# A change to a kernel

A Trainium2 kernel in Tile. Each change is traced through the code before it is run; then its result is given, and at the end why.

## The inputs

From the reference program:

~~~python
D_MODEL = 1024
BATCH = 1
SEQ = 512
DEPTH = 2
N_META = 16
CHUNK = 64
N_PAD = CHUNK - N_META
GDN_HEADS = D_MODEL // 128
GDN_DK = 128
GDN_DV = 128
GDN_QK = GDN_HEADS * GDN_DK
GDN_V = GDN_HEADS * GDN_DV
CONV_K = 5
CONV_DIM = 2 * GDN_QK + GDN_V
RET_HEADS = D_MODEL // 256
RET_DK = 256
RET_DV = 512
RET_QK = RET_HEADS * RET_DK
RET_V = RET_HEADS * RET_DV
ROPE_BASE = 10000.0
FFN_HIDDEN = -(-8 * D_MODEL // (3 * 256)) * 256
SPLIT_SIZES = (CONV_DIM, GDN_V, 2 * GDN_HEADS, 2 * GDN_HEADS, RET_QK, RET_QK, RET_V, RET_V, D_MODEL, D_MODEL)
N_IN = CONV_DIM + GDN_V + 4 * GDN_HEADS + 2 * RET_QK + 2 * RET_V + 2 * D_MODEL
EPS = 1e-6
kernel_name = "hybrid_gdn_retention_encoder"
_drawn_inputs = setup_inputs
def setup_inputs(seed: int = 0) -> dict:
    key = jax.random.key(seed)
    ks = jax.random.split(key, 20)
    f32 = jnp.float32
    def dense(k, shape, fan_in):
        return jax.random.normal(k, shape, f32) * (fan_in ** -0.5)
    def gain(k, shape):
        return 1.0 + 0.02 * jax.random.normal(k, shape, f32)
    x = jax.random.normal(ks[0], (BATCH, SEQ, D_MODEL), f32)
    meta_tokens = jax.random.normal(ks[1], (N_META, D_MODEL), f32)
    norm_mix = gain(ks[2], (DEPTH, D_MODEL))
    w_in = dense(ks[3], (DEPTH, D_MODEL, N_IN), D_MODEL)
    conv_w = dense(ks[4], (DEPTH, CONV_K, CONV_DIM), CONV_K)
    gdn_a_log = jnp.log(jax.random.uniform(ks[5], (DEPTH, 2, GDN_HEADS), f32, 1.0, 16.0))
    dt = jnp.exp(jax.random.uniform(ks[6], (DEPTH, 2, GDN_HEADS), f32, math.log(1e-3), math.log(1e-1)))
    gdn_dt_bias = dt + jnp.log(-jnp.expm1(-dt))
    gdn_norm = gain(ks[7], (DEPTH, GDN_DV))
    base_logit = jnp.log(2.0 ** (5.0 + jnp.arange(RET_HEADS, dtype=f32)) - 1.0)
    ret_decay_logit = base_logit + 0.1 * jax.random.normal(ks[8], (DEPTH, 2, RET_HEADS), f32)
    w_up_a = dense(ks[9], (DEPTH, GDN_V, D_MODEL), GDN_V)
    w_up_b = dense(ks[10], (DEPTH, RET_V, D_MODEL), RET_V)
    w_out = dense(ks[11], (DEPTH, D_MODEL, D_MODEL), D_MODEL)
    norm_ffn = gain(ks[12], (DEPTH, D_MODEL))
    w_ffn_in = dense(ks[13], (DEPTH, D_MODEL, 2 * FFN_HIDDEN), D_MODEL)
    w_ffn_out = dense(ks[14], (DEPTH, FFN_HIDDEN, D_MODEL), FFN_HIDDEN)
    norm_final = gain(ks[15], (D_MODEL,))
    return {"x": x, "meta_tokens": meta_tokens, "norm_mix": norm_mix, "w_in": w_in, "conv_w": conv_w,
            "gdn_a_log": gdn_a_log, "gdn_dt_bias": gdn_dt_bias, "gdn_norm": gdn_norm,
            "ret_decay_logit": ret_decay_logit, "w_up_a": w_up_a, "w_up_b": w_up_b, "w_out": w_out,
            "norm_ffn": norm_ffn, "w_ffn_in": w_ffn_in, "w_ffn_out": w_ffn_out, "norm_final": norm_final}
def setup_inputs(seed=0):
    import zlib
    import numpy as np
    out = dict(_drawn_inputs(seed))
    spreads = {}
    factors = {'gdn_norm': 5.774, 'norm_ffn': 2.815, 'norm_final': 2.862}
    for name, (base, spread) in spreads.items():
        noise = np.random.default_rng([zlib.crc32(name.encode()), seed]).standard_normal(out[name].shape)
        drawn = base * np.exp(spread * noise) if base else spread * noise
        out[name] = __import__('jax').numpy.asarray(drawn.astype(out[name].dtype))
    for name, factor in factors.items():
        out[name] = (out[name] * factor).astype(out[name].dtype)
    return out
~~~

## The kernel

This version passes the check below.

~~~python
from contextlib import ExitStack
import numpy as np
import concourse.bass as bass
import concourse.tile as tile
from concourse import mybir
from concourse._compat import with_exitstack
F32 = mybir.dt.float32
F32R = mybir.dt.float32r
AF = mybir.ActivationFunctionType
ALU = mybir.AluOpType
AX = mybir.AxisListType
PSUM = bass.MemoryType.PSUM
DRAM = bass.MemoryType.DRAM
P = 128
D = 1024
KT = D // P
NM = 16
SEQ = 512
L = NM + SEQ
NC = 4
NCH = NC + 1
DEPTH = 2
H = 8
RH = 4
DV = 512
FFN = 2816
FT = FFN // P
EPS = 1e-6
SW = L + 400
NA = 80.0
NB = 100.0
NL = 75.0
GF = 2
VERB = False
DC = 'sync'
DS = 'sync'
DL = 'gpsimd'
UB = 5
TB = 4
TCKW = dict(schedule_with_timeline_sim=True)
PRI = 300
WB = (2, 3)
C_Z, C_AB, C_QB, C_KB, C_VB, C_GB, C_GA, C_GT = 3072, 4096, 4128, 5152, 6176, 8224, 10272, 11296
def host_constants():
    j = np.arange(P)[:, None]
    i = np.arange(P)[None, :]
    f = np.float32
    big = f(-30000.0)
    blk = j // 32
    half = 64
    inv = 10000.0 ** (-np.arange(P, dtype=np.float64) / P)
    ang = inv[:, None] * np.arange(L, dtype=np.float64)[None, :]
    rel = (np.arange(SW)[None, :] - 400) - j
    cols = {
        "ident": np.eye(P),
        "ones": np.ones((P, P)),
        "triF": (j <= i) * 1.0,
        "triB": (j >= i) * 1.0,
        "maskF": np.where(i >= j, 0.0, big),
        "maskB": np.where(i <= j, 0.0, big),
        "lvF": ((j // half == i // half) & (blk % 2 == 1) & ((i // 32) % 2 == 0)) * 1.0,
        "lvB": ((j // half == i // half) & (blk % 2 == 0) & ((i // 32) % 2 == 1)) * 1.0,
        "bm": (blk == np.arange(4)[None, :]) * 1.0,
        "cos": np.cos(ang),
        "sin": np.sin(ang),
        "rel": rel,
    }
    off, n = {}, 0
    for k, v in cols.items():
        off[k] = (n, v.shape[1])
        n += v.shape[1]
    a = np.concatenate([np.asarray(v, f) for v in cols.values()], axis=1)
    return np.ascontiguousarray(a), off
CONST, COFF = host_constants()
def bc(ap, shape):
    return ap.to_broadcast(shape)
@with_exitstack
def trunk(ctx: ExitStack, tc: tile.TileContext, x, meta, norm_mix, w_in, conv_w, a_log, dt_bias, gdn_norm,
          ret_logit, w_up_a, w_up_b, w_out, norm_ffn, w_ffn_in, w_ffn_out, norm_final, constd, out):
    nc = tc.nc
    cp = ctx.enter_context(tc.tile_pool(name="cp", bufs=1))
    dp = ctx.enter_context(tc.tile_pool(name="dp", bufs=1, space=DRAM))
    wp = ctx.enter_context(tc.tile_pool(name="wp", bufs=2))
    xp = ctx.enter_context(tc.tile_pool(name="xp", bufs=1))
    tp = ctx.enter_context(tc.tile_pool(name="tp", bufs=TB))
    pmm = ctx.enter_context(tc.tile_pool(name="pmm", bufs=2, space=PSUM))
    pmx = ctx.enter_context(tc.tile_pool(name="pmx", bufs=2, space=PSUM))
    pmc = ctx.enter_context(tc.tile_pool(name="pmc", bufs=4, space=PSUM))
    def mm(o, l, r, start=True, stop=True):
        nc.tensor.matmul(o, lhsT=l, rhs=r, start=start, stop=stop)
    def stt(o, a, s, b, op0, op1, eng=None):
        (eng or nc.vector).scalar_tensor_tensor(out=o, in0=a, scalar=s, in1=b, op0=op0, op1=op1)
    def tt(o, a, b, op, eng=None):
        (eng or nc.vector).tensor_tensor(out=o, in0=a, in1=b, op=op)
    def ts(o, a, s, op, eng=None, s2=None, op2=None):
        kw = {} if op2 is None else {"op1": op2}
        (eng or nc.vector).tensor_scalar(out=o, in0=a, scalar1=s, scalar2=s2, op0=op, **kw)
    def act(o, a, f, **kw):
        nc.scalar.activation(o, a, f, **kw)
    def tmp(name="t"):
        return tp.tile([P, L + 4], F32, name=name, tag="t")
    def ctmp(name="u"):
        return tp.tile([P, L + 4], F32, name=name, tag="u", bufs=UB)
    def pt(name="px"):
        return pmx.tile([P, 512], F32, name=name, tag="mx")
    def ct(name="pc"):
        return pmc.tile([P, 512], F32, name=name, tag="mc")
    MUL, ADD, SUB, MIN = ALU.mult, ALU.add, ALU.subtract, ALU.min
    cst = {}
    for k in ("ident", "ones", "triF", "triB", "maskF", "maskB", "lvF", "lvB", "bm", "cos", "sin"):
        o, n = COFF[k]
        cst[k] = cp.tile([P, n], F32, name="c_" + k)
        nc.sync.dma_start(cst[k], constd[:, o:o + n])
    ident, ones = cst["ident"], cst["ones"]
    biasc = cp.tile([P, 4], F32, name="biasc")
    nc.vector.memset(biasc[:, 0:1], EPS)
    nc.vector.memset(biasc[:, 1:2], 4 * 256 * EPS)
    nc.vector.memset(biasc[:, 2:3], 4 * 128 * EPS * 4 * EPS)
    cw = cp.tile([P, DEPTH, 120], F32, name="cw")
    for l in range(DEPTH):
        raw = tp.tile([120, P], F32, name="cwr", tag="t")
        nc.sync.dma_start(raw, conv_w[l].rearrange("t (i p) -> (t i) p", p=P))
        ps = pt()
        nc.tensor.transpose(ps[:, :120], raw, ident[:120, :120])
        nc.vector.tensor_copy(cw[:, l, :], ps[:, :120])
    gain = cp.tile([P, 42], F32, name="gain")
    raw = tp.tile([42, P], F32, name="gr", tag="t")
    nc.sync.dma_start(raw[0:16, :], norm_mix.rearrange("l (i p) -> (l i) p", p=P))
    nc.sync.dma_start(raw[16:32, :], norm_ffn.rearrange("l (i p) -> (l i) p", p=P))
    nc.sync.dma_start(raw[32:40, :], norm_final.rearrange("(i p) -> i p", p=P))
    nc.sync.dma_start(raw[40:42, :], gdn_norm)
    ps = pt()
    nc.tensor.transpose(ps[:, :42], raw, ident[:42, :42])
    nc.vector.tensor_copy(gain, ps[:, :42])
    prm = cp.tile([P, 80], F32, name="prm")
    nc.sync.dma_start(prm[:, 0:32], a_log.rearrange("l d h -> (l d h)").partition_broadcast(P))
    nc.sync.dma_start(prm[:, 32:64], dt_bias.rearrange("l d h -> (l d h)").partition_broadcast(P))
    nc.sync.dma_start(prm[:, 64:80], ret_logit.rearrange("l d h -> (l d h)").partition_broadcast(P))
    def softplus(o, z, n):
        t = [tp.tile([P, 80], F32, name=f"sp{q}", tag="u", bufs=UB)[:, :n] for q in range(4)]
        y, s, s2, q = t
        act(y, z, AF.Abs)
        act(y, y, AF.Exp, scale=-1.0)
        ts(s, y, 2.0, ADD)
        nc.vector.reciprocal(s, s)
        tt(s, s, y, MUL)
        tt(s2, s, s, MUL)
        ts(q, s2, 1.0 / 15.0, MUL)
        for k in (13, 11, 9, 7, 5, 3):
            stt(q, q, 1.0 / k, s2, ADD, MUL)
        stt(q, q, 1.0, s, ADD, MUL)
        ts(s, z, 0.0, ALU.max)
        stt(o, q, 2.0, s, MUL, ADD)
    nea = cp.tile([P, 32], F32, name="nea")
    act(nea, prm[:, 0:32], AF.Exp)
    ts(nea, nea, -1.0, MUL)
    lg = cp.tile([P, 16], F32, name="lg")
    ts(lg, prm[:, 64:80], -1.0, MUL)
    softplus(lg, lg, 16)
    lgn = cp.tile([P, 16], F32, name="lgn")
    nc.vector.tensor_copy(lgn, lg)
    ts(lg, lg, -1.0, MUL)
    hd = dp.tile([KT, P, L], F32, name="hd")
    def split(hi, lo, src):
        nc.scalar.copy(hi, src)
        tt(lo, src, hi.bitcast(F32), SUB)
    def weights(src, c0, kt=8):
        with tc.high_priority(offset=PRI):
            raw = wp.tile([P, 8, P], F32, name="wraw", tag="wraw", bufs=WB[0])
            nc.sync.dma_start(raw[:, :kt], src[:, c0:c0 + P].rearrange("(k p) c -> p k c", p=P))
            hi = wp.tile([P, 8, P], F32R, name="whi", tag="whi", bufs=WB[1])
            lo = wp.tile([P, 8, P], F32R, name="wlo", tag="wlo", bufs=WB[1])
            split(hi[:, :kt], lo[:, :kt], raw[:, :kt])
        return hi, lo
    def mm3(ps, w, xh, xl, kt, n0, n, first=True, last=True, k0=0):
        hi, lo = w
        for k in range(kt):
            a, b = xh(k0 + k)[:, n0:n0 + n], xl(k0 + k)[:, n0:n0 + n]
            mm(ps[:, :n], hi[:, k, :], a, start=first and k == 0, stop=False)
            mm(ps[:, :n], hi[:, k, :], b, start=False, stop=False)
            mm(ps[:, :n], lo[:, k, :], a, start=False, stop=last and k == kt - 1)
    FULL = [(0, 264), (264, 264)]
    TAIL = [(NM, 512)]
    def rsqrt(dst, src, scale, bias):
        act(dst, src, AF.Ln, scale=scale, bias=bias)
        act(dst, dst, AF.Exp, scale=-0.5)
    def norm(hs, g0, halves):
        t0 = halves[0][0]
        accs = tmp("nacc")
        for i in range(KT):
            sq = accs if i == 0 else tmp("nsq")
            act(sq[:, t0:L], hs[i][:, t0:L], AF.Square)
            if i:
                tt(accs[:, t0:L], accs[:, t0:L], sq[:, t0:L], ADD)
        rs = tmp("nrs")
        for n0, n in halves:
            ps = pt("nps")
            mm(ps[:, :n], ones, accs[:, n0:n0 + n])
            rsqrt(rs[:, n0:n0 + n], ps[:, :n], 1.0 / D, biasc[:, 0:1])
        xh, xl = [], []
        for i in range(KT):
            xn = tmp("nxn")
            stt(xn[:, t0:L], hs[i][:, t0:L], gain[:, g0 + i:g0 + i + 1], rs[:, t0:L], MUL, MUL)
            a = xp.tile([P, L], F32R, name="xh", tag="xh", bufs=8)
            b = xp.tile([P, L], F32R, name="xl", tag="xl", bufs=8)
            split(a[:, t0:L], b[:, t0:L], xn[:, t0:L])
            xh.append(a)
            xl.append(b)
        return xh, xl
    with tc.tile_pool(name="ip", bufs=1) as ip:
        xt = ip.tile([P, NC, D], F32, name="xt")
        nc.sync.dma_start(xt, x[0].rearrange("(c p) d -> p c d", p=P))
        mt = ip.tile([NM, D], F32, name="mt")
        nc.sync.dma_start(mt, meta)
        hs = []
        for i in range(KT):
            h = ip.tile([P, L], F32, name="h0", tag="h0", bufs=8)
            ps = pt()
            for c in range(NC):
                nc.tensor.transpose(ps[:, c * P:(c + 1) * P], xt[:, c, i * P:(i + 1) * P], ident)
            nc.vector.tensor_copy(h[:, NM:L], ps)
            ps = pt()
            nc.tensor.transpose(ps[:, 0:NM], mt[:, i * P:(i + 1) * P], ident[:NM, :NM])
            nc.scalar.copy(h[:, 0:NM], ps[:, 0:NM])
            nc.sync.dma_start(hd[i], h)
            hs.append(h)
        xn = norm(hs, 0, FULL)
    for l in range(DEPTH):
        xn = layer(tc, nc, locals(), l, xn)
def layer(tc, nc, env, l, xn):
    (x, cp, dp, wp, xp, tp, mm, stt, tt, ts, act, tmp, ctmp, pt, ct, pmm, cst, ident, ones, biasc, cw, gain, prm, softplus,
     nea, lg, lgn, hd, split, weights, mm3, FULL, TAIL, rsqrt, norm, constd, out, w_in, w_up_a, w_up_b, w_out,
     w_ffn_in, w_ffn_out, MUL, ADD, SUB, MIN) = (env[k] for k in (
        "x", "cp", "dp", "wp", "xp", "tp", "mm", "stt", "tt", "ts", "act", "tmp", "ctmp", "pt", "ct", "pmm", "cst", "ident", "ones",
        "biasc", "cw", "gain", "prm", "softplus", "nea", "lg", "lgn", "hd", "split", "weights", "mm3", "FULL", "TAIL",
        "rsqrt", "norm", "constd", "out", "w_in", "w_up_a", "w_up_b", "w_out", "w_ffn_in", "w_ffn_out",
        "MUL", "ADD", "SUB", "MIN"))
    last = l == DEPTH - 1
    tail = TAIL if last else FULL
    t0 = NM if last else 0
    W = w_in[l]
    def acc(tiles):
        return lambda k: tiles[k]
    def project(src, c0, nt, xs, halves, consume, kts=(8,)):
        xh, xl = xs
        for t in range(nt):
            pss = [pmm.tile([P, 512], F32, name="mmps", tag="mm") for _ in halves]
            k0 = 0
            for j, kt in enumerate(kts):
                w = weights(src[k0 * P:(k0 + kt) * P], c0 + t * P, kt)
                for (n0, n), ps in zip(halves, pss):
                    mm3(ps, w, acc(xh), acc(xl), kt, n0, n, first=j == 0, last=j == len(kts) - 1, k0=k0)
                k0 += kt
            for (n0, n), ps in zip(halves, pss):
                consume(t, n0, n, ps[:, :n])
    od_a = dp.tile([H, P, L], F32, name="od_a", tag="od_a", bufs=2)
    od_b = dp.tile([16, P, L], F32, name="od_b", tag="od_b", bufs=2)
    zd = dp.tile([H, P, L], F32, name="zd", tag="zd", bufs=2)
    gd = dp.tile([16, P, L], F32, name="gd", tag="gd", bufs=2)
    msd = dp.tile([12, L], F32, name="msd", tag="msd", bufs=2)
    rsd = dp.tile([12, L], F32, name="rsd", tag="rsd", bufs=2)
    mixctx = ExitStack()
    sp = mixctx.enter_context(tc.tile_pool(name=f"sp{l}", bufs=1))
    gp = mixctx.enter_context(tc.tile_pool(name=f"gp{l}", bufs=2))
    rp = mixctx.enter_context(tc.tile_pool(name=f"rp{l}", bufs=1))
    g = sp.tile([P, 80], F32, name="g")
    beta = sp.tile([P, 2, NCH, H], F32, name="beta")
    gc = sp.tile([P, 2, NCH, H], F32, name="gc")
    gt = sp.tile([P, 2, NCH, H], F32, name="gt")
    negc = sp.tile([P, 2, NCH, H], F32, name="negc")
    sS = sp.tile([P, 2, NCH, H], F32, name="sS")
    eS = sp.tile([P, 2, NCH, H], F32, name="eS")
    grow = dp.tile([16, L], F32, name="grow", tag="grow", bufs=2)
    def scalars():
        ab = ctmp("ab")
        def consume(t, n0, n, ps):
            nc.vector.tensor_copy(ab[0:32, n0:n0 + n], ps[0:32])
        project(W, C_AB, 1, xn, FULL, consume)
        ps = ct("abt")
        for c in range(NC):
            nc.tensor.transpose(ps[:, c * 32:(c + 1) * 32], ab[0:32, NM + c * P:NM + (c + 1) * P], ident[:32, :32])
        nc.tensor.transpose(ps[0:NM, P:P + 32], ab[0:32, 0:NM], ident[:32, :32])
        abt = tp.tile([P, NCH, 2, 16], F32, name="abt", tag="t")
        nc.vector.memset(abt[:, NC], 0.0)
        nc.vector.tensor_copy(abt[:, 0:NC].rearrange("p c s h -> p (c s h)"), ps[:, 0:P])
        nc.vector.tensor_copy(abt[0:NM, NC].rearrange("p s h -> p (s h)"), ps[0:NM, P:P + 32])
        z = tp.tile([P, 80], F32, name="zz", tag="t")
        tt(z.rearrange("p (c h) -> p c h", c=NCH), abt[:, :, 0, :],
           bc(prm[:, 32 + 16 * l:48 + 16 * l].unsqueeze(1), [P, NCH, 16]), ADD)
        softplus(g, z, 80)
        g3 = g.rearrange("p (c h) -> p c h", c=NCH)
        tt(g3, g3, bc(nea[:, 16 * l:16 * l + 16].unsqueeze(1), [P, NCH, 16]), MUL)
        bsrc = abt[:, :, 1, :].rearrange("p c (d h) -> p d c h", d=2)
        for d in range(2):
            act(beta[:, d], bsrc[:, d], AF.Tanh, scale=0.5)
        ts(beta, beta, 0.5, MUL, s2=0.5, op2=ADD)
        g4 = g.rearrange("p (c d h) -> p d c h", c=NCH, d=2)
        ps = ct("gcps")
        tri = (cst["triF"], cst["triB"])
        for d in range(2):
            mm(ps[:, d * 32:(d + 1) * 32], tri[d], g4[:, d, 0:NC])
            mm(ps[:, 64 + d * 40:64 + d * 40 + 32], ones, g4[:, d, 0:NC])
            mm(ps[:, 64 + d * 40 + 32:64 + d * 40 + 40], ones[0:NM, :], g4[0:NM, d, NC])
            mm(ps[0:NM, 144 + d * 8:152 + d * 8], tri[d][0:NM, 0:NM], g4[0:NM, d, NC])
        nc.vector.memset(gc[:, :, NC], 0.0)
        nc.vector.tensor_copy(gc[:, :, 0:NC], ps[:, 0:64].rearrange("p (d c h) -> p d c h", d=2, c=NC))
        nc.vector.tensor_copy(gc[0:NM, :, NC], ps[0:NM, 144:160].rearrange("p (d h) -> p d h", d=2))
        nc.vector.tensor_copy(gt.rearrange("p d c h -> p (d c h)"), ps[:, 64:144])
        act(negc, gc, AF.Exp)
        ts(negc, negc, -1.0, MUL)
        tt(sS, gt, gc, SUB)
        act(sS, sS, AF.Exp)
        act(eS, gt, AF.Exp)
        for d in range(2):
            ps = ct("grps")
            nc.tensor.transpose(ps[0:32, 0:P], gc[:, d, 0:NC], ident)
            nc.tensor.transpose(ps[0:8, P:P + NM], gc[0:NM, d, NC], ident[:NM, :NM])
            gr = tp.tile([32, P + NM], F32, name="gr", tag="u", bufs=UB)
            nc.vector.tensor_copy(gr[:, 0:P], ps[0:32, 0:P])
            nc.vector.tensor_copy(gr[0:8, P:], ps[0:8, P:P + NM])
            for c in range(NC):
                getattr(nc, DC).dma_start(grow[d * 8:d * 8 + 8, NM + c * P:NM + (c + 1) * P], gr[c * 8:c * 8 + 8, 0:P])
            getattr(nc, DC).dma_start(grow[d * 8:d * 8 + 8, 0:NM], gr[0:8, P:])
    def tok(c):
        return (NM + c * P, P) if c < NC else (0, NM)
    def gdn_front(h, st):
        hh = h % 2
        qk = gp.tile([P, 2, L], F32, name="qk", tag="qk", bufs=2)
        v2 = ctmp("v2")
        for s in range(3):
            xc = ctmp("xc")
            nc.gpsimd.memset(xc[:, 0:2], 0.0)
            nc.gpsimd.memset(xc[:, L + 2:L + 4], 0.0)
            def consume(t, n0, n, ps):
                nc.scalar.copy(xc[:, 2 + n0:2 + n0 + n], ps)
            yield from units(W, s * 1024 + h * P, 1, xn, FULL, consume)
            ac = ctmp("ac")
            i = s * 8 + h
            ts(ac[:, :L], xc[:, 0:L], cw[:, l, i:i + 1], MUL)
            for t in range(1, 5):
                stt(ac[:, :L], xc[:, t:t + L], cw[:, l, t * 24 + i:t * 24 + i + 1], ac[:, :L], MUL, ADD)
            th = xc[:, :L]
            act(th, ac[:, :L], AF.Tanh, scale=0.5)
            stt(qk[:, s] if s < 2 else v2[:, :L], th, 1.0, ac[:, :L], ADD, MUL)
        q, k = qk[:, 0], qk[:, 1]
        ktok = gp.tile([P, NCH, P], F32, name="ktok", tag="ktok", bufs=2)
        vtok = gp.tile([P, NCH, P], F32, name="vtok", tag="vtok", bufs=2)
        pm = ct("kvm")
        for s, (src, dst) in enumerate(((k, ktok), (v2, vtok))):
            ps = ct("kvt")
            for c in range(NC):
                n0, n = tok(c)
                nc.tensor.transpose(ps[:, c * P:(c + 1) * P], src[:, n0:n0 + n], ident)
            nc.tensor.transpose(pm[0:NM, s * P:(s + 1) * P], src[:, 0:NM], ident)
            nc.scalar.copy(dst[:, 0:NC].rearrange("p c d -> p (c d)"), ps)
        nc.vector.tensor_copy(ktok[0:NM, NC], pm[0:NM, 0:P])
        nc.vector.tensor_copy(vtok[0:NM, NC], pm[0:NM, P:2 * P])
        ssk = st["ssk"]
        sq = ctmp("ksq")
        tt(sq[:, 0:512], ktok[:, 0:NC].rearrange("p c d -> p (c d)"), ktok[:, 0:NC].rearrange("p c d -> p (c d)"), MUL)
        nc.vector.tensor_reduce(out=ssk[:, hh, 0:NC], in_=sq[:, 0:512].rearrange("p (c d) -> p c d", c=NC), op=ADD, axis=AX.X)
        tt(sq[0:NM, 0:P], ktok[0:NM, NC], ktok[0:NM, NC], MUL)
        nc.vector.tensor_reduce(out=ssk[0:NM, hh, NC:NCH], in_=sq[0:NM, 0:P], op=ADD, axis=AX.X)
        st[h] = dict(q=q, k=k, ktok=ktok, vtok=vtok)
    def gdn_products(h, st):
        s = st[h]
        hh = h % 2
        q, k = s["q"], s["k"]
        kk, kq, km = ct("kk"), ct("kq"), ct("km")
        for c in range(NCH):
            n0, n = tok(c)
            a = kk[:, c * P:(c + 1) * P] if c < NC else km[0:NM, 0:NM]
            b = kq[:, c * P:(c + 1) * P] if c < NC else km[0:NM, NM:2 * NM]
            mm(a, k[:, n0:n0 + n], k[:, n0:n0 + n])
            mm(b, k[:, n0:n0 + n], q[:, n0:n0 + n])
        yield 0.4
        s["gr"], s["N"], s["P"], s["Pm"] = [], [], [], []
        cn = st["cn"]
        for d in range(2):
            gr = gp.tile([P, L], F32, name="gcr", tag="gcr", bufs=4)
            getattr(nc, DC).dma_start(gr, grow[d * 8 + h:d * 8 + h + 1, :].partition_broadcast(P))
            dd = tp.tile([P, NC, P], F32, name="dd", tag="u", bufs=UB)
            dm = gp.tile([NM, NM], F32, name="dm", tag="dm", bufs=2)
            mk = cst["maskF"] if d == 0 else cst["maskB"]
            for c in range(NCH):
                n0, n = tok(c)
                o = dd[:, c] if c < NC else dm
                stt(o, gr[0:n, n0:n0 + n], gc[0:n, d, c, h:h + 1], mk[0:n, 0:n], SUB, MIN)
            act(dd, dd, AF.Exp)
            act(dm, dm, AF.Exp)
            yield 1.6
            N = gp.tile([P, NC, P], F32, name="N", tag="NQ", bufs=8)
            Nm = gp.tile([32, 32], F32, name="Nm", tag="Nm", bufs=4)
            nc.vector.memset(Nm, 0.0)
            Pt = gp.tile([P, NC, P], F32, name="P", tag="P", bufs=4)
            Pm = gp.tile([NM, NM], F32, name="Pm", tag="Pm", bufs=6)
            for c in range(NC):
                stt(N[:, c], kk[:, c * P:(c + 1) * P], cn[:, d, c, hh:hh + 1], dd[:, c], MUL, MUL)
            stt(Nm[0:NM, 0:NM], km[0:NM, 0:NM], cn[0:NM, d, NC, hh:hh + 1], dm, MUL, MUL)
            yield 1.3
            j = hh * 2 + d
            src, srcm = N, Nm
            if d == 1:
                src = tp.tile([P, NC, P], F32, name="NT", tag="u", bufs=UB)
                nc.vector.transpose(src.rearrange("p c d -> p (c d)"), N.rearrange("p c d -> p (c d)"))
                srcm = gp.tile([32, 32], F32, name="NmT", tag="NmT", bufs=2)
                nc.vector.transpose(srcm, Nm)
            nd = dp.tile([P, NC, P], F32, name="nd", tag="nd", bufs=8)
            getattr(nc, DC).dma_start(nd, src)
            w0 = st["w0"]
            for c in range(NC):
                base = nd[:, c, :]
                blocks = bass.AP(base.tensor, base.offset, [[32 * NC * P + 32, 4], [NC * P, 32], [1, 32]])
                getattr(nc, DC).dma_start(w0[j * 16 + c * 4:j * 16 + c * 4 + 4, :].rearrange("b (r i) -> b r i", r=32), blocks)
            ndm = dp.tile([32, 32], F32, name="ndm", tag="ndm", bufs=8)
            getattr(nc, DC).dma_start(ndm, srcm)
            getattr(nc, DC).dma_start(w0[64 + j:65 + j, :], ndm.rearrange("r i -> (r i)").unsqueeze(0))
            tt(Pt.rearrange("p c d -> p (c d)"), kq, dd.rearrange("p c d -> p (c d)"), MUL)
            tt(Pm, km[0:NM, NM:2 * NM], dm, MUL)
            s["gr"].append(gr)
            s["N"].append(N)
            s["P"].append(Pt)
            s["Pm"].append(Pm)
            yield 1.2
    def gdn_decayed(h, st):
        s = st[h]
        for d in range(2):
            gr = s["gr"][d]
            act(gr, gr, AF.Exp)
            tt(gr, gr, s["q"], MUL)
        for c in range(NCH):
            n = tok(c)[1]
            vt = s["vtok"][0:n, c]
            ts(vt, vt, st["nk"][0:n, c, h % 2:h % 2 + 1], MUL)
        yield 2.2
    def gdn_solve(st):
        w0 = st["w0"]
        w3 = w0.rearrange("p (r i) -> p r i", r=32)
        nc.gpsimd.memset(w0[:, 0:1024:33], 1.0)
        for q in range(30, 0, -1):
            n = 31 - q
            t = gp.tile([68, 256], F32, name="st", tag="st", bufs=2)[:, :q * n].rearrange("p (j i) -> p j i", j=q)
            tt(t, bc(w3[:, 0:q, q:q + 1], [68, q, n]), bc(w3[:, q:q + 1, q + 1:32], [68, q, n]), MUL)
            tt(w3[:, 0:q, q + 1:32], w3[:, 0:q, q + 1:32], t, ADD)
            if q % 2:
                yield 1.05
        xd = dp.tile([68, 1024], F32, name="xd", tag="xd", bufs=2)
        getattr(nc, DC).dma_start(xd, w0)
        st["xd"] = xd
        yield 4.0
    def gdn_levels(h, d, st):
        s = st[h]
        j = (h % 2) * 2 + d
        xd = st["xd"]
        N = s["N"][d]
        qc = gp.tile([P, NC, 32], F32, name="qc", tag="qc", bufs=4)
        base = xd[j * 16:j * 16 + 16, :]
        getattr(nc, DC).dma_start(qc, bass.AP(base.tensor, base.offset, [[32, P], [4096, NC], [1, 32]]))
        A = gp.tile([P, NC, P], F32, name="QT", tag="NQ", bufs=8)
        B = gp.tile([P, NC, P], F32, name="QT2", tag="NQ", bufs=8)
        for c in range(NC):
            tt(A[:, c].rearrange("p (b i) -> p b i", b=4), bc(qc[:, c].unsqueeze(1), [P, 4, 32]),
               bc(cst["bm"].unsqueeze(2), [P, 4, 32]), MUL)
        ps = ct("tq")
        for c in range(NC):
            nc.tensor.transpose(ps[:, c * P:(c + 1) * P], A[:, c], ident)
        nc.scalar.copy(B.rearrange("p c d -> p (c d)"), ps)
        yield 1.0
        Q, T = (A, B) if d == 0 else (B, A)
        fl = lambda a: a.rearrange("p c d -> p (c d)")
        lv = cst["lvF"] if d == 0 else cst["lvB"]
        ps = ct("lvy")
        for c in range(NC):
            mm(ps[:, c * P:(c + 1) * P], N[:, c], T[:, c])
        Y = tp.tile([P, NC, P], F32, name="Y", tag="u", bufs=UB)
        tt(Y, ps.rearrange("p (c d) -> p c d", c=NC), bc(lv.unsqueeze(1), [P, NC, P]), MUL)
        yield 0.8
        lo, hi = slice(0, 64), slice(64, 128)
        a, b = (lo, hi) if d == 0 else (hi, lo)
        p1, p2 = ct("lvt"), ct("lvq")
        for c in range(NC):
            mm(p1[a, c * 64:(c + 1) * 64], Q[a, c, a], Y[a, c, a])
            mm(p2[:, c * P:(c + 1) * P], Y[:, c], Q[:, c])
        tt(T[a, :, a], T[a, :, a], p1[a, 0:256].rearrange("p (c d) -> p c d", c=NC), ADD)
        tt(fl(Q), fl(Q), p2, ADD)
        yield 1.3
        ps = ct("l64")
        for c in range(NC):
            mm(ps[b, c * 64:(c + 1) * 64], N[a, c, b], T[a, c, a])
        Y2 = gp.tile([P, NC, 64], F32, name="Y2", tag="Y2", bufs=2)
        nc.scalar.copy(Y2[b], ps[b, 0:256].rearrange("p (c d) -> p c d", c=NC))
        yield 0.7
        ps = ct("l64b")
        for c in range(NC):
            mm(ps[a, c * 64:(c + 1) * 64], Y2[b, c], Q[b, c, b])
        nc.vector.tensor_copy(Q[a, :, b], ps[a, 0:256].rearrange("p (c d) -> p c d", c=NC))
        Qm = gp.tile([NM, NM], F32, name="Qm", tag="Qm", bufs=6)
        mb = xd[64 + j:65 + j, :]
        if d == 0:
            getattr(nc, DC).dma_start(Qm, bass.AP(mb.tensor, mb.offset, [[32, NM], [1, NM]]))
        else:
            with nc.allow_non_contiguous_dma(reason="16 x 16 block, transposed"):
                getattr(nc, DC).dma_start(Qm, bass.AP(mb.tensor, mb.offset, [[1, NM], [32, NM]]))
        s["Q%d" % d], s["Qm%d" % d] = Q, Qm
        yield 0.7
    ORDER = ([NC, 0, 1, 2, 3], [3, 2, 1, 0, NC])
    def gdn_scan(hs, st):
        S = {}
        begun = set()
        for step in range(NCH):
            combos = []
            for h in hs:
                for d in range(2):
                    c = ORDER[d][step]
                    dead = last and c == NC
                    end = step == NCH - 1
                    if not (end and dead):
                        combos.append((h, d, c, dead, end) + tok(c))
            rs, xs = {}, {}
            for h, d, c, dead, end, n0, n in combos:
                s = st[h]
                if (h, d) not in S:
                    rs[h, d] = s["vtok"][0:n, c]
                    continue
                ps = ct("ks")
                mm(ps[0:n, 0:P], s["k"][:, n0:n0 + n], S[h, d])
                r = gp.tile([P, P], F32, name="r", tag="r", bufs=4)[0:n]
                stt(r, ps[0:n, 0:P], negc[0:n, d, c, h:h + 1], s["vtok"][0:n, c], MUL, ADD)
                rs[h, d] = r
                yield 0.35
            for h, d, c, dead, end, n0, n in combos:
                s, hh = st[h], h % 2
                ps = ct("yy")
                Q = s["Q%d" % d][:, c] if c < NC else s["Qm%d" % d]
                mm(ps[0:n, 0:P], Q, rs[h, d])
                xx = gp.tile([P, 2, P], F32, name="xx", tag="xx", bufs=4)
                if not end:
                    act(xx[0:n, 1], ps[0:n, 0:P], AF.Copy, scale=st["cs"][0:n, d, c, hh:hh + 1])
                if not dead:
                    ts(xx[0:n, 0], ps[0:n, 0:P], st["cc"][0:n, d, c, hh:hh + 1], MUL)
                xs[h, d] = xx
                yield 0.5
            for h, d, c, dead, end, n0, n in combos:
                s, xx, prev = st[h], xs[h, d], S.get((h, d))
                if not end:
                    p2 = ct("sn")
                    mm(p2[:, 0:P], s["ktok"][0:n, c], xx[0:n, 1])
                    S2 = gp.tile([P, P], F32, name="S", tag="S", bufs=8)
                    if prev is None:
                        nc.vector.tensor_copy(S2, p2[:, 0:P])
                    else:
                        stt(S2, prev, eS[:, d, c, h:h + 1], p2[:, 0:P], MUL, ADD)
                    S[h, d] = S2
                if not dead:
                    po = ct("oo")
                    Pt = s["P"][d][:, c] if c < NC else s["Pm"][d]
                    if prev is not None:
                        mm(po[:, 0:n], prev, s["gr"][d][:, n0:n0 + n], stop=False)
                    mm(po[:, 0:n], xx[0:n, 0], Pt, start=prev is None)
                    o = s["o"][:, n0:n0 + n]
                    if (h, c) in begun:
                        tt(o, o, po[:, 0:n], ADD)
                    else:
                        nc.scalar.copy(o, po[:, 0:n])
                        begun.add((h, c))
                yield 0.6
    def mean_square(row, sq, scale, bias):
        ms = ctmp("ms")[0:1]
        for n0, n in tail:
            ps = ct("oms")
            mm(ps[0:1, :n], ones[:, 0:1], sq[:, n0:n0 + n])
            ts(ms[:, n0:n0 + n], ps[0:1, :n], scale, MUL, s2=bias, op2=ADD)
        getattr(nc, DS).dma_start(msd[row:row + 1, t0:L], ms[:, t0:L])
    def gdn_out(h, st):
        s = st[h]
        o, q = s["o"], s["q"]
        getattr(nc, DS).dma_start(od_a[h, :, t0:L], o[:, t0:L])
        sq, q2 = ctmp("osq"), ctmp("q2")
        act(sq[:, t0:L], o[:, t0:L], AF.Square)
        act(q2[:, t0:L], q[:, t0:L], AF.Square)
        stt(sq[:, t0:L], q2[:, t0:L], 128.0 * 128.0 * EPS, sq[:, t0:L], MUL, ADD)
        yield 1.0
        mean_square(h, sq, 4.0 / 128.0, 4 * 128 * EPS * 4 * EPS)
        yield 1.0
    def gated(dst):
        def consume(t, n0, n, ps):
            th = tp.tile([P, 512], F32, name="gth", tag="th", bufs=2)
            act(th[:, :n], ps, AF.Tanh, scale=0.5)
            stt(dst[:, n0:n0 + n], th[:, :n], 1.0, ps, ADD, MUL)
        return consume
    def gdn_begin(gi, st):
        hs = (2 * gi, 2 * gi + 1)
        st["ssk"] = gp.tile([P, 2, NCH], F32, name="ssk", tag="ssk")
        nc.vector.memset(st["ssk"], 0.0)
        st["w0"] = gp.tile([68, 1024], F32, name="w0", tag="w0", bufs=1)
        for h in hs:
            yield from gdn_front(h, st)
            st[h]["o"] = gp.tile([P, L], F32, name="oacc", tag="oacc", bufs=2)
            if gi == 0 and h == 0:
                scalars()
    def gdn_chain(gi, st):
        hs = (2 * gi, 2 * gi + 1)
        nk = gp.tile([P, NCH, 2], F32, name="nk", tag="nk")
        ssv = st["ssk"].rearrange("p h c -> p c h")
        rk = gp.tile([P, NCH, 2], F32, name="rk", tag="rk")
        ts(rk, ssv, 4 * EPS, ADD)
        act(nk, rk, AF.Ln)
        act(nk, nk, AF.Exp, scale=0.5)
        ts(nk, nk, 0.5, MUL)
        nc.vector.reciprocal(rk, rk)
        cc = gp.tile([P, 2, NCH, 2], F32, name="cc", tag="cc")
        cs = gp.tile([P, 2, NCH, 2], F32, name="cs", tag="cs")
        for d in range(2):
            tt(cc[:, d], beta[:, d, :, 2 * gi:2 * gi + 2], rk, MUL)
            tt(cs[:, d], cc[:, d], sS[:, d, :, 2 * gi:2 * gi + 2], MUL)
        cn = gp.tile([P, 2, NCH, 2], F32, name="cn", tag="cn")
        ts(cn, cc, -1.0, MUL)
        st.update(nk=nk, cc=cc, cs=cs, cn=cn)
        yield 1.0
        for h in hs:
            yield from gdn_products(h, st)
        for h in hs:
            yield from gdn_decayed(h, st)
        yield from gdn_solve(st)
        for h in hs:
            gens = [gdn_levels(h, d, st) for d in range(2)]
            for stage in range(5):
                for gen in gens:
                    yield next(gen)
            for gen in gens:
                gen.close()
        yield from gdn_scan(hs, st)
        for pair in zip(*[gdn_out(h, st) for h in hs]):
            yield sum(pair)
    def retention(h):
        strip = rp.tile([P, SW], F32, name="strip", tag="strip")
        o0 = COFF["rel"][0]
        nc.sync.dma_start(strip, constd[:, o0:o0 + SW])
        for a0 in (0, SW // 2):
            sl = slice(a0, a0 + SW // 2)
            u = tmp("su")[:, 0:SW // 2]
            ts(u, strip[:, sl], lgn[:, 8 * l + 4 + h:8 * l + 5 + h], MUL)
            stt(strip[:, sl], strip[:, sl], lg[:, 8 * l + h:8 * l + h + 1], u, MUL, MIN)
        act(strip, strip, AF.Exp)
        tt(strip[:, 400:400 + P], strip[:, 400:400 + P], ident, ADD)
        rot = []
        for s, (c0, hv) in enumerate(((C_QB, tail), (C_KB, FULL))):
            pre = [tmp("rp0"), tmp("rp1")]
            def consume(t, n0, n, ps):
                nc.scalar.copy(pre[t][:, n0:n0 + n], ps)
            yield from units(W, c0 + h * 256, 2, xn, hv, consume)
            r = rp.tile([P, 2, L], F32, name="rot", tag="rot", bufs=2)
            u = tmp("ru")
            sl = slice(hv[0][0], L)
            cos, sin = cst["cos"][:, sl], cst["sin"][:, sl]
            tt(r[:, 0, sl], pre[0][:, sl], cos, MUL)
            tt(u[:, sl], pre[1][:, sl], sin, MUL)
            tt(r[:, 0, sl], r[:, 0, sl], u[:, sl], SUB)
            u = tmp("ru")
            tt(r[:, 1, sl], pre[0][:, sl], sin, MUL)
            tt(u[:, sl], pre[1][:, sl], cos, MUL)
            tt(r[:, 1, sl], r[:, 1, sl], u[:, sl], ADD)
            rot.append(r)
        q, k = rot
        for hz in (2 * h, 2 * h + 1):
            z = tmp("z")
            yield from units(W, C_Z + hz * P, 1, xn, tail, gated(z))
            getattr(nc, DS).dma_start(zd[hz, :, t0:L], z[:, t0:L])
        pr = []
        for c in range(NCH):
            m0, m = tok(c)
            o = rp.tile([P, L], F32, name="pr", tag="pr", bufs=5)
            base = 400 - m0
            for n0, n in tail:
                ps = pt("rs")
                for e in range(2):
                    mm(ps[0:m, :n], k[:, e, m0:m0 + m], q[:, e, n0:n0 + n], start=e == 0, stop=e == 1)
                tt(o[0:m, n0:n0 + n], ps[0:m, :n], strip[0:m, base + n0:base + n0 + n], MUL)
            pr.append(o)
            yield 1.8
        sqa = rp.tile([P, L], F32, name="rsq", tag="rsq", bufs=1)
        for dv in range(4):
            vc = tmp("rvc")
            def consume(t, n0, n, ps):
                nc.scalar.copy(vc[:, n0:n0 + n], ps)
            yield from units(W, C_VB + h * DV + dv * P, 1, xn, FULL, consume)
            vt = rp.tile([P, NCH, P], F32, name="rv", tag="rv", bufs=2)
            ps = pt("rvt")
            for c in range(NC):
                n0, n = tok(c)
                nc.tensor.transpose(ps[:, c * P:(c + 1) * P], vc[:, n0:n0 + n], ident)
            nc.scalar.copy(vt[:, 0:NC], ps.rearrange("p (c d) -> p c d", c=NC))
            pm = pt("rvm")
            nc.tensor.transpose(pm[0:NM, 0:P], vc[:, 0:NM], ident)
            nc.scalar.copy(vt[0:NM, NC], pm[0:NM, 0:P])
            gs = tmp("rg")
            yield from units(W, C_GB + h * DV + dv * P, 1, xn, tail, gated(gs))
            o = tmp("ro")
            sq = sqa if dv == 0 else tmp("rsq2")
            for n0, n in tail:
                ps = pt("rpv")
                for c in range(NCH):
                    m = tok(c)[1]
                    mm(ps[:, :n], vt[0:m, c], pr[c][0:m, n0:n0 + n], start=c == 0, stop=c == NCH - 1)
                act(sq[:, n0:n0 + n], ps[:, :n], AF.Square)
                tt(o[:, n0:n0 + n], ps[:, :n], gs[:, n0:n0 + n], MUL)
            getattr(nc, DS).dma_start(od_b[h * 4 + dv, :, t0:L], o[:, t0:L])
            if dv:
                tt(sqa[:, t0:L], sqa[:, t0:L], sq[:, t0:L], ADD)
            yield 4.5
        mean_square(H + h, sqa, 4.0 / DV, 4 * 256 * EPS)
    def merge_gates(i0, i1):
        for i in range(i0, i1):
            th = tmp("mg")
            def consume(t, n0, n, ps):
                act(th[:, n0:n0 + n], ps, AF.Tanh, scale=0.5)
            yield from units(W, C_GA + i * P, 1, xn, tail, consume)
            getattr(nc, DS).dma_start(gd[i, :, t0:L], th[:, t0:L])
    def units(src, c0, nt, xs, halves, consume):
        for t in range(nt):
            project(src, c0 + t * P, 1, xs, halves, lambda _, n0, n, ps: consume(t, n0, n, ps))
            yield 5.4
    def weave(a, na, b, nb):
        i = j = 0.0
        live = True
        for y in b:
            j += y
            while live and i * nb < j * na:
                x = next(a, None)
                live = x is not None
                i += x or 0.0
        for x in a:
            i += x
        if VERB and l == 0:
            print("weave", i, na, j, nb)
    for gi in range(4):
        st = {}
        weave(merge_gates(GF * gi, GF * gi + GF), GF * 5.4, gdn_begin(gi, st), 32.0)
        weave(gdn_chain(gi, st), NA, retention(gi), NB if gi < 3 else NL)
    mixctx.close()
    bpool = tc.tile_pool(name=f"bp{l}", bufs=1, reuse_waits="tile")
    bp = bpool.__enter__()
    def inverse_roots(r0, n):
        r = tp.tile([8, L], F32, name="ir", tag="u", bufs=UB)[0:n]
        getattr(nc, DL).dma_start(r[:, t0:L], msd[r0:r0 + n, t0:L])
        rsqrt(r[:, t0:L], r[:, t0:L], 1.0, 0.0)
        getattr(nc, DL).dma_start(rsd[r0:r0 + n, t0:L], r[:, t0:L])
    def spread(row):
        r = ctmp("rs")
        getattr(nc, DL).dma_start(r[:, t0:L], rsd[row:row + 1, t0:L].partition_broadcast(P))
        return r
    def split_tile(o):
        a = bp.tile([P, L], F32R, name="oh", tag="f", bufs=44)
        b = bp.tile([P, L], F32R, name="ol", tag="f", bufs=44)
        split(a[:, t0:L], b[:, t0:L], o[:, t0:L])
        return a, b
    def load_a():
        inverse_roots(0, 8)
        res = []
        for h in range(H):
            o, z, rs = tmp("lo"), ctmp("lz"), spread(h)
            getattr(nc, DL).dma_start(o[:, t0:L], od_a[h, :, t0:L])
            getattr(nc, DL).dma_start(z[:, t0:L], zd[h, :, t0:L])
            stt(o[:, t0:L], o[:, t0:L], gain[:, 40 + l:41 + l], rs[:, t0:L], MUL, MUL)
            tt(o[:, t0:L], o[:, t0:L], z[:, t0:L], MUL)
            res.append(split_tile(o))
        return [x[0] for x in res], [x[1] for x in res]
    def load_b():
        inverse_roots(8, 4)
        res = []
        for i in range(16):
            if i % 4 == 0:
                rs = spread(8 + i // 4)
            o = tmp("lo")
            getattr(nc, DL).dma_start(o[:, t0:L], od_b[i, :, t0:L])
            tt(o[:, t0:L], o[:, t0:L], rs[:, t0:L], MUL)
            res.append(split_tile(o))
        return [x[0] for x in res], [x[1] for x in res]
    oa = load_a()
    for _ in merge_gates(4 * GF, 16):
        pass
    ms = []
    for i in range(4):
        gts, mt = [], []
        for t in range(2):
            gt_ = tmp("ga")
            getattr(nc, DL).dma_start(gt_[:, t0:L], gd[2 * i + t, :, t0:L])
            gts.append(gt_)
            mt.append(bp.tile([P, L], F32, name="mrg", tag="mrg", bufs=8))
        def consume(t, n0, n, ps):
            stt(mt[t][:, n0:n0 + n], gts[t][:, n0:n0 + n], 1.0, ps, ADD, MUL)
        project(w_up_a[l], i * 256, 2, oa, tail, consume)
        ms += mt
    ob = load_b()
    mh, ml = [], []
    for i in range(8):
        gt_ = tmp("gb")
        getattr(nc, DL).dma_start(gt_[:, t0:L], gd[8 + i, :, t0:L])
        y = tmp("yb")
        def consume(t, n0, n, ps):
            stt(y[:, n0:n0 + n], gt_[:, n0:n0 + n], 1.0, ps, ADD, MUL)
        project(w_up_b[l], i * P, 1, ob, tail, consume, (8, 8))
        tt(y[:, t0:L], y[:, t0:L], ms[i][:, t0:L], ADD)
        a = xp.tile([P, L], F32R, name="xh", tag="xh", bufs=8)
        b = xp.tile([P, L], F32R, name="xl", tag="xl", bufs=8)
        split(a[:, t0:L], b[:, t0:L], y[:, t0:L])
        mh.append(a)
        ml.append(b)
    def residual(src, kts, xs, nxt):
        hs = []
        for i in range(8):
            h = tmp("hold")
            nc.sync.dma_start(h[:, t0:L], hd[i, :, t0:L])
            hn = bp.tile([P, L], F32, name="hn", tag="mrg", bufs=8)
            def consume(t, n0, n, ps):
                stt(hn[:, n0:n0 + n], ps, 0.5, h[:, n0:n0 + n], MUL, ADD)
            project(src, i * P, 1, xs, tail, consume, kts)
            if nxt:
                nc.sync.dma_start(hd[i, :, t0:L], hn[:, t0:L])
            hs.append(hn)
        return hs
    hs = residual(w_out[l], (8,), (mh, ml), True)
    x2 = norm(hs, 16 + 8 * l, tail)
    fh, fl_ = [], []
    for i in range(FT):
        gate = tmp("fg")
        project(w_ffn_in[l], i * P, 1, x2, tail, gated(gate))
        f = tmp("ff")
        def consume(t, n0, n, ps):
            tt(f[:, n0:n0 + n], gate[:, n0:n0 + n], ps, MUL)
        project(w_ffn_in[l], FFN + i * P, 1, x2, tail, consume)
        a, b = split_tile(f)
        fh.append(a)
        fl_.append(b)
    hs = residual(w_ffn_out[l], (8, 8, 6), (fh, fl_), not last)
    if not last:
        xn = norm(hs, 8 * (l + 1), FULL)
        bpool.__exit__(None, None, None)
        return xn
    accs = tmp("facc")
    for i in range(KT):
        sq = accs if i == 0 else tmp("fsq")
        act(sq[:, t0:L], hs[i][:, t0:L], AF.Square)
        if i:
            tt(accs[:, t0:L], accs[:, t0:L], sq[:, t0:L], ADD)
    rs = tmp("frs")
    ps = pt("fps")
    mm(ps, ones, accs[:, NM:L])
    rsqrt(rs[:, NM:L], ps, 1.0 / D, biasc[:, 0:1])
    fin = []
    for i in range(KT):
        stt(hs[i][:, t0:L], hs[i][:, t0:L], gain[:, 32 + i:33 + i], rs[:, t0:L], MUL, MUL)
    for c in range(NC):
        for j in range(2):
            ot = tp.tile([P, 512], F32, name="ot", tag="t")
            ps = pt("ops")
            for i in range(4):
                nc.tensor.transpose(ps[:, i * P:(i + 1) * P], hs[4 * j + i][:, NM + c * P:NM + (c + 1) * P], ident)
            (nc.scalar.copy if j else nc.vector.tensor_copy)(ot, ps)
            nc.sync.dma_start(out[0, c * P:(c + 1) * P, j * 512:(j + 1) * 512], ot)
    bpool.__exit__(None, None, None)
    return None
_INS = ["x", "meta_tokens", "norm_mix", "w_in", "conv_w", "gdn_a_log", "gdn_dt_bias", "gdn_norm", "ret_decay_logit",
        "w_up_a", "w_up_b", "w_out", "norm_ffn", "w_ffn_in", "w_ffn_out", "norm_final"]
def kernel(**inputs):
    import concourse.bacc as bacc
    from concourse.bass_utils import run_bass_kernel_spmd as run
    nc = bacc.Bacc("TRN2", target_bir_lowering=False, num_devices=1)
    arrays, args = {}, []
    given = [(n, np.ascontiguousarray(inputs[n])) for n in _INS] + [("const", CONST)]
    for name, a in given:
        arrays[f"in_{name}_dram"] = a
        args.append(nc.dram_tensor(f"in_{name}_dram", a.shape, mybir.dt.from_np(a.dtype), kind="ExternalInput").ap())
    args.append(nc.dram_tensor("out_0_dram", (1, SEQ, D), F32, kind="ExternalOutput").ap())
    with tile.TileContext(nc) as tc:
        trunk(tc, *args)
    r = run(nc, [arrays], core_ids=[0])
    return r.results[0]["out_0_dram"]
~~~

## The check

Each version is built for the chip and then run in the instruction-level simulator with its race detector on. The run must end, and the outputs must be finite and agree with the reference within bounds. A version can fail by a data race, a semaphore race, a deadlock, NaN or inf, wrong values, a read of memory that it has not written, or a refusal by the build. The simulator fills memory that was never written with NaN and refuses most reads of bytes that still belong to an earlier tile. Tile gives a tile its slot at its first write; tiles of one tag take their slots in the order in which the code first writes them, while other ready work may be reordered; a deadlock over slots is found when the kernel is built.

## Change 1, to the kernel above

~~~diff
--- before.py
+++ after.py
@@ -28,13 +28,13 @@
 EPS = 1e-6
 SW = L + 400
 NA = 80.0
-NB = 100.0
-NL = 75.0
+NB = 90.0
+FR = 0.9
 GF = 2
 VERB = False
 DC = 'sync'
 DS = 'sync'
-DL = 'gpsimd'
+DL = 'sync'
 UB = 5
 TB = 4
 TCKW = dict(schedule_with_timeline_sim=True)
@@ -261,8 +261,8 @@
     rsd = dp.tile([12, L], F32, name="rsd", tag="rsd", bufs=2)
     mixctx = ExitStack()
     sp = mixctx.enter_context(tc.tile_pool(name=f"sp{l}", bufs=1))
+    rp = mixctx.enter_context(tc.tile_pool(name=f"rp{l}", bufs=1))
     gp = mixctx.enter_context(tc.tile_pool(name=f"gp{l}", bufs=2))
-    rp = mixctx.enter_context(tc.tile_pool(name=f"rp{l}", bufs=1))
     g = sp.tile([P, 80], F32, name="g")
     beta = sp.tile([P, 2, NCH, H], F32, name="beta")
     gc = sp.tile([P, 2, NCH, H], F32, name="gc")
@@ -632,7 +632,7 @@
         yield from gdn_scan(hs, st)
         for pair in zip(*[gdn_out(h, st) for h in hs]):
             yield sum(pair)
-    def retention(h):
+    def retention(h, filler):
         strip = rp.tile([P, SW], F32, name="strip", tag="strip")
         o0 = COFF["rel"][0]
         nc.sync.dma_start(strip, constd[:, o0:o0 + SW])
@@ -662,10 +662,7 @@
             tt(r[:, 1, sl], r[:, 1, sl], u[:, sl], ADD)
             rot.append(r)
         q, k = rot
-        for hz in (2 * h, 2 * h + 1):
-            z = tmp("z")
-            yield from units(W, C_Z + hz * P, 1, xn, tail, gated(z))
-            getattr(nc, DS).dma_start(zd[hz, :, t0:L], z[:, t0:L])
+        yield from filler
         pr = []
         for c in range(NCH):
             m0, m = tok(c)
@@ -720,26 +717,49 @@
         for t in range(nt):
             project(src, c0 + t * P, 1, xs, halves, lambda _, n0, n, ps: consume(t, n0, n, ps))
             yield 5.4
+    def z_gates(h0, h1):
+        for h in range(h0, h1):
+            z = tmp("z")
+            yield from units(W, C_Z + h * P, 1, xn, tail, gated(z))
+            getattr(nc, DS).dma_start(zd[h, :, t0:L], z[:, t0:L])
     def weave(a, na, b, nb):
         i = j = 0.0
-        live = True
-        for y in b:
+        while j < nb:
+            y = next(b, None)
+            if y is None:
+                break
             j += y
-            while live and i * nb < j * na:
+            while a is not None and i * nb * FR < j * na:
                 x = next(a, None)
-                live = x is not None
-                i += x or 0.0
-        for x in a:
+                if x is None:
+                    a = None
+                    break
+                i += x
+        for x in a or ():
             i += x
         if VERB and l == 0:
             print("weave", i, na, j, nb)
+    def filling():
+        for h in range(3):
+            yield from retention(h, z_gates(2 * h, 2 * h + 2))
+        yield from z_gates(6, 8)
+        yield from merge_gates(4 * GF, 14)
+    fill = filling()
     for gi in range(4):
         st = {}
-        weave(merge_gates(GF * gi, GF * gi + GF), GF * 5.4, gdn_begin(gi, st), 32.0)
-        weave(gdn_chain(gi, st), NA, retention(gi), NB if gi < 3 else NL)
+        extra = merge_gates(GF * gi, GF * gi + GF)
+        weave(gdn_begin(gi, st), 32.0, extra, GF * 5.4)
+        for _ in extra:
+            pass
+        weave(gdn_chain(gi, st), NA, fill, NB)
+    for _ in fill:
+        pass
+    for _ in retention(3, merge_gates(14, 16)):
+        pass
     mixctx.close()
-    bpool = tc.tile_pool(name=f"bp{l}", bufs=1, reuse_waits="tile")
-    bp = bpool.__enter__()
+    bctx = ExitStack()
+    b0 = bctx.enter_context(tc.tile_pool(name=f"b0{l}", bufs=1, reuse_waits="tile"))
+    bp = bctx.enter_context(tc.tile_pool(name=f"bp{l}", bufs=1, reuse_waits="tile"))
     def inverse_roots(r0, n):
         r = tp.tile([8, L], F32, name="ir", tag="u", bufs=UB)[0:n]
         getattr(nc, DL).dma_start(r[:, t0:L], msd[r0:r0 + n, t0:L])
@@ -749,9 +769,10 @@
         r = ctmp("rs")
         getattr(nc, DL).dma_start(r[:, t0:L], rsd[row:row + 1, t0:L].partition_broadcast(P))
         return r
-    def split_tile(o):
-        a = bp.tile([P, L], F32R, name="oh", tag="f", bufs=44)
-        b = bp.tile([P, L], F32R, name="ol", tag="f", bufs=44)
+    def split_tile(o, low=False):
+        pool, tag, n = (b0, "f0", 18) if low else (bp, "f", 26)
+        a = pool.tile([P, L], F32R, name="oh", tag=tag, bufs=n)
+        b = pool.tile([P, L], F32R, name="ol", tag=tag, bufs=n)
         split(a[:, t0:L], b[:, t0:L], o[:, t0:L])
         return a, b
     def load_a():
@@ -774,11 +795,9 @@
             o = tmp("lo")
             getattr(nc, DL).dma_start(o[:, t0:L], od_b[i, :, t0:L])
             tt(o[:, t0:L], o[:, t0:L], rs[:, t0:L], MUL)
-            res.append(split_tile(o))
+            res.append(split_tile(o, 5 <= i < 14))
         return [x[0] for x in res], [x[1] for x in res]
     oa = load_a()
-    for _ in merge_gates(4 * GF, 16):
-        pass
     ms = []
     for i in range(4):
         gts, mt = [], []
@@ -829,13 +848,13 @@
         def consume(t, n0, n, ps):
             tt(f[:, n0:n0 + n], gate[:, n0:n0 + n], ps, MUL)
         project(w_ffn_in[l], FFN + i * P, 1, x2, tail, consume)
-        a, b = split_tile(f)
+        a, b = split_tile(f, i < 9)
         fh.append(a)
         fl_.append(b)
     hs = residual(w_ffn_out[l], (8, 8, 6), (fh, fl_), not last)
     if not last:
         xn = norm(hs, 8 * (l + 1), FULL)
-        bpool.__exit__(None, None, None)
+        bctx.close()
         return xn
     accs = tmp("facc")
     for i in range(KT):
@@ -858,7 +877,7 @@
                 nc.tensor.transpose(ps[:, i * P:(i + 1) * P], hs[4 * j + i][:, NM + c * P:NM + (c + 1) * P], ident)
             (nc.scalar.copy if j else nc.vector.tensor_copy)(ot, ps)
             nc.sync.dma_start(out[0, c * P:(c + 1) * P, j * 512:(j + 1) * 512], ot)
-    bpool.__exit__(None, None, None)
+    bctx.close()
     return None
 _INS = ["x", "meta_tokens", "norm_mix", "w_in", "conv_w", "gdn_a_log", "gdn_dt_bias", "gdn_norm", "ret_decay_logit",
         "w_up_a", "w_up_b", "w_out", "norm_ffn", "w_ffn_in", "w_ffn_out", "norm_final"]
~~~

### Trace

**Step 1. The hunks in order.**
- Constants: `NB` 100 to 90, `NL` removed, `FR` added; `DL` goes from the gpsimd queue to sync (loads of `msd`, `rsd`, `od_a`, `od_b`, `zd`, `gd` and the store of `rsd`).
- `rp` is opened before `gp`, so the SBUF stack is `sp`, `rp`, `gp`.
- `retention(h, filler)` takes its z work from outside; `z_gates` holds that code (tag "t", DRAM `zd`).
- `weave` stops after `nb` units of `b` and drains `a`; `filling()` is one generator kept across all four `gi`.
- After the loop come the rest of `fill` and `retention(3, merge_gates(14, 16))`. The merge gates after `load_a` go.
- `bp` becomes `b0` (tag "f0", 18) and `bp` (tag "f", 26, plus "mrg"). `split_tile` gets `low`; `bctx` closes both.

**Step 2. Is each DRAM row written before its read?** `gd`: `extra` covers 0 to 7 (`GF * gi, GF * gi + GF`), `merge_gates(4 * GF, 14)` covers 8 to 13, and the last retention's filler covers 14 and 15. All sixteen precede the first `gd` load in code. `zd`: fillers 0–1, 2–3, 4–5, then `z_gates(6, 8)`. `od_b` and `msd` rows 8 to 11 come from retention 0, 1, 2 in `fill` and 3 explicitly. Every row is covered.

**Step 3. Does a generator lose its tail?** In `weave(gdn_begin(gi, st), 32.0, extra, 10.8)` two trips give j = 5.4 and 10.8, and the loop stops with `extra` suspended after its second projection, before its `gd` store. `for _ in extra: pass` runs that store. For `a`: with j = 5.4 the test `i * 10.8 * 0.9 < 172.8` admits i up to 17.8, so four yields, i = 21.6, which includes `scalars()`. With j = 10.8 the bound is 35.6, so `gdn_begin` ends at 32.4 and `a` becomes None; `a or ()` is then empty. For the chain, `for x in a or ()` drains it. `for _ in fill` drains the rest of `fill`. No statement after a yield is dropped.

**Step 4. How far does `fill` run per trip?** One retention yields 21.6 + 10.8 + 9 + 4 × 15.3 = 102.6. Trip 0 reaches 87.3 after three `dv` rounds, then 92.7 and stops with `vc` of the last round held. Trip 1 finishes retention 0 at j = 9.9, and ends at 92.7 in retention 1 with `gs` held. The total is 307.8 + 10.8 + 32.4 = 351, against four trips of at least 90, so the last trip exhausts it: `next(b, None)` gives None and breaks.

**Step 5. Can tag "t" (4 slots) jam with a held tile?** `gdn_begin` for gi > 0 writes no "t" tile; `extra` writes one `th` at a time. Held `vc` or `gs`, plus `th`, is two. If a retention is suspended in its rope, two `pre` plus one `th` is three. At gi = 0, `fill` has not begun, and `scalars` needs `abt` and `zz` beside `th`: three. Inside retention the largest set is `pre` twice plus one `u`, or `gs`, `o`, `sq`. Four slots suffice on every trip.

**Step 6. Can PSUM tag "mc" (4 slots) jam?** This placement is new. At trip 1, j = 9.9, the chain may run while `i * 81 < 792`: 1.0, then head 2's products to 9.6, then one more yield to 10.0, where `kk`, `kq`, `km` of head 3 are live. The next `fill` step runs `mean_square(H + h, ...)`, which writes `ct("oms")`: the fourth slot. Layer 0 needs two halves, but the first is freed by its own `ts(ms..., ps[0:1, :n], ...)`, which reads nothing from the chain. The second then follows. Its `ms` uses tag "u": with `dd` and `NT` at most three of five. In `gdn_levels` no `ct` tile crosses a yield; only `Y` does on "u", two at most. This closes with a slot to spare in time, though none in number.

**Step 7. `rp` slots across trips.** `strip` (1), `rot` (2), `pr` (5), `rsq` (1), `rv` (2) belong to one retention; the next one starts only after `mean_square` of the former is written. `retention(3)` starts after `fill` is empty. `w0` with `bufs=1` is reused only after the prior chain has drained in code. No held tile blocks a later one.

**Step 8. The split of the 44 slots.** `load_a` writes 16 "f" tiles. `load_b`: i = 0..4 gives 10 more, 26 in all; i = 5..13 gives 18 "f0"; i = 14, 15 needs four "f" slots freed from `oa`. All readers of `oa` are in `project(w_up_a[l], ...)`, which stands before `ob = load_b()`. FFN: i < 9 gives 18 "f0", i = 9..21 gives 13 × 2 = 26 "f". Old holders end in `w_up_b`'s projection. The lists keep index order, so `k0 + k` picks the same values. Is the split larger? 18 + 26 = 44, plus 8 "mrg", so 52 × 2112 B as before.

**Step 9. Do overlaid pools race or close out of order?** `mixctx` closes `gp`, `rp`, `sp`; `bctx` closes `bp`, then `b0`: both last-in first-out. `sp` + `rp` is about 32 KB and `b0` is 38016 B, so `b0` overlaps `rp` and a little of `gp`. Both pools carry `reuse_waits="tile"`, the mode already used over these same pools, and the generators using `rp` are all exhausted before `mixctx.close()`. The closure's `xn` is rebound only at `xn = norm(hs, ...)`, after every generator has ended.

**Step 10. Loads on sync.** None casts (all F32), accumulates or transposes; the Trainium skill's DMA page ties casts and accumulates to GpSimd, so sync is allowed. `rsd[row:row + 1, ...].partition_broadcast(P)` has the form of the `grow` load already on sync. The skill also warns that one queue does not order a read after an earlier DMA's write. Here `rsd` is stored and reloaded on sync; `rsd`, `msd`, `od_a`, `zd` are Tile pool tiles from `dp`, so Tile places the completion waits between store and load. Descriptor counts are far below 65,535 per engine. The sync stream follows the scheduled order, so a wait there is on earlier work.

**Step 11. Names.** `NL` has no remaining reader; `FR`, `z_gates`, `filling` are defined before their calls; `split_tile(o)` in `load_a` defaults to `low=False`. The `consume` closures over `z`, `th`, `vc` run within `project`, before those names are rebound.

**Step 12. Weighing.** No fault emerged. The riskiest new access is the `oms` PSUM tile taken while `kk`, `kq`, `km` are held; it is closed by the `ts` that frees it independently of the chain. Arithmetic per element is unchanged, so values should agree. The forecast is a pass, with some residual doubt over slot scheduling at build time.

Verdict before the run: it passes the check (chance of passing: 88 in 100).

### Result

The version passed the check.

## Why change 1 passed

A near version produced NaN or inf:

~~~text
NonfiniteError: gd_336 has 67584 nan elements, 100%
~~~

From that version to this one:

~~~diff
--- before.py
+++ after.py
@@ -30,5 +30,5 @@
 NA = 80.0
 NB = 90.0
-FR = 0.7
+FR = 0.9
 GF = 2
 VERB = False
@@ -748,5 +748,8 @@
     for gi in range(4):
         st = {}
-        weave(gdn_begin(gi, st), 32.0, merge_gates(GF * gi, GF * gi + GF), GF * 5.4)
+        extra = merge_gates(GF * gi, GF * gi + GF)
+        weave(gdn_begin(gi, st), 32.0, extra, GF * 5.4)
+        for _ in extra:
+            pass
         weave(gdn_chain(gi, st), NA, fill, NB)
     for _ in fill:
~~~

The change is most fragile in the new `weave`. Its loop `while j < nb:` stops consuming `b` by count and leaves that generator suspended.

For `merge_gates(GF * gi, GF * gi + GF)` the count is exact: two yields of 5.4 reach `GF * 5.4` = 10.8. The second yield comes from `units`, after the projection of the second gate. The store that follows it, `getattr(nc, DS).dma_start(gd[i, :, t0:L], th[:, t0:L])`, has then not been traced.

The passing version keeps the generator as `extra` and runs `for _ in extra: pass`, which issues that store.

The near version passed the generator inline and dropped it, so `gd` rows 1, 3, 5 and 7 had no writer. Its message fits: 67584 = 128 × 528, one whole `gd` row of layer 0, all NaN. Layer 1 stores only 512 columns. The message names no row; row 1 is the likely one, as the first of the four that the code loads. Its `FR = 0.7` changes only how fast `a` advances.

The other suspended generator, `fill`, is kept across trips; by the count of step 4 the last `weave` exhausts it, and `for _ in fill` would run any rest. In the earlier kernel `for y in b` exhausted `b`. The rule comes from the code: a statement after a generator's yield runs only if the generator is resumed. The message shows the effect.

On a chip. No chip run of this version is shown, and a pass in the simulator leaves that open.

The trace in hindsight. The forecast was right. Step 3 decided it: it found `extra` suspended "after its second projection, before its `gd` store" and closed that with `for _ in extra: pass`, exactly what the near version lacked.

Step 3's remark that `for _ in fill` drains the rest of `fill` is loose: by step 4's count the last trip has already exhausted it, so that loop has nothing left to run. Recounted: 102.6 per retention, 351 in `fill`, chain bound 792 / 81 = 9.78, 16 + 10 = 26 "f" tiles, 18 "f0", 38016 B.

Step 12 named the `oms` PSUM tile as the riskiest access, though the dropped store was the nearer danger. The pass settles, for the build and simulator, the doubts about "mc" slots in step 6 and overlaid pools in step 9. Step 9 rested partly on `reuse_waits="tile"`, whose workings are not printed.

To carry over. When a loop that exhausted a Python generator is changed to stop at a count, find the statements after its last counted yield and check that a later line resumes the generator so that they, stores above all, are still issued.
